# A change to a kernel

A Trainium2 kernel in raw Bass. Each change is traced through the code before it is run; then its result is given, and at the end why.

## The inputs

From the reference program:

~~~python
D_MODEL = 1024
BATCH = 1
SEQ = 128
DEPTH = 1
DEC_BATCH = 1
DEC_SEQ = 1024
PAST_LEN = 256
GRID_W = 64
A_HEADS = 4
A_HEAD_DIM = 64
A_WIDTH = A_HEADS * A_HEAD_DIM
CHUNK = 128
POOL_WINDOWS = (2, 4, 8, 16)
POOL_GROUP = 64
B_WIDTH = len(POOL_WINDOWS) * POOL_GROUP
C_HEADS = 8
QK_NOPE = 64
QK_ROPE = 32
V_DIM = 64
Q_LORA = 384
KV_LORA = 256
C_WIDTH = C_HEADS * V_DIM
MIX_WIDTH = A_WIDTH + B_WIDTH + C_WIDTH
ROPE_AXIS = QK_ROPE // 2
ROPE_THETA = 10000.0
Q_BLOCK = 128
ATTN_SCALE = (QK_NOPE + QK_ROPE) ** -0.5
OFF_U = 0
OFF_V = OFF_U + A_WIDTH
OFF_P = OFF_V + A_WIDTH
OFF_CQ = OFF_P + B_WIDTH
OFF_CKV = OFF_CQ + Q_LORA
OFF_KR = OFF_CKV + KV_LORA
PROJ_COLS = OFF_KR + QK_ROPE
N_EXPERTS = 16
EXPERT_FF = 1024
EC_CAPACITY = 2
NORM_EPS = 1e-6
kernel_name = "hybrid_diffusion_ec_mla_step"
_drawn_inputs = setup_inputs
def setup_inputs(seed: int = 0) -> dict:
    key = jax.random.key(seed)
    ks = jax.random.split(key, 26)
    f32 = jnp.float32
    def nrm(k, shape, scale):
        return jax.random.normal(k, shape, f32) * scale
    return {
        "x_prompt": nrm(ks[0], (BATCH, SEQ, D_MODEL), 1.0),
        "x_sample": nrm(ks[1], (DEC_BATCH, DEC_SEQ, D_MODEL), 1.0),
        "cache_ckv": nrm(ks[2], (DEC_BATCH, DEPTH, PAST_LEN, KV_LORA), 1.0),
        "cache_krope": nrm(ks[3], (DEC_BATCH, DEPTH, PAST_LEN, QK_ROPE), 1.0),
        "c": nrm(ks[4], (DEC_BATCH, D_MODEL), 1.0),
        "c_ctx": nrm(ks[5], (D_MODEL,), 1.0),
        "w_ada": nrm(ks[6], (DEPTH, D_MODEL, 6 * D_MODEL), 0.5 * D_MODEL ** -0.5),
        "b_ada": nrm(ks[7], (DEPTH, 6 * D_MODEL), 0.01),
        "norm1_g": 1.0 + nrm(ks[8], (DEPTH, D_MODEL), 0.05),
        "norm2_g": 1.0 + nrm(ks[9], (DEPTH, D_MODEL), 0.05),
        "w_in": nrm(ks[10], (DEPTH, D_MODEL, PROJ_COLS), D_MODEL ** -0.5),
        "w_s": nrm(ks[11], (DEPTH, A_HEADS, CHUNK, CHUNK), CHUNK ** -0.5),
        "b_s": 1.0 + nrm(ks[12], (DEPTH, A_HEADS, CHUNK), 0.1),
        "w_pool": nrm(ks[13], (DEPTH, len(POOL_WINDOWS), POOL_GROUP, POOL_GROUP), POOL_GROUP ** -0.5),
        "pool_scale": 1.0 + nrm(ks[14], (DEPTH, B_WIDTH), 0.1),
        "q_norm_g": 1.0 + nrm(ks[15], (DEPTH, Q_LORA), 0.05),
        "w_qb": nrm(ks[16], (DEPTH, Q_LORA, C_HEADS * (QK_NOPE + QK_ROPE)), Q_LORA ** -0.5),
        "kv_norm_g": 1.0 + nrm(ks[17], (DEPTH, KV_LORA), 0.05),
        "w_kvb": nrm(ks[18], (DEPTH, KV_LORA, C_HEADS * (QK_NOPE + V_DIM)), KV_LORA ** -0.5),
        "w_out": nrm(ks[19], (DEPTH, MIX_WIDTH, D_MODEL), MIX_WIDTH ** -0.5),
        "w_router": nrm(ks[20], (DEPTH, D_MODEL, N_EXPERTS), D_MODEL ** -0.5),
        "w_e1": nrm(ks[21], (DEPTH, N_EXPERTS, D_MODEL, EXPERT_FF), D_MODEL ** -0.5),
        "w_e3": nrm(ks[22], (DEPTH, N_EXPERTS, D_MODEL, EXPERT_FF), D_MODEL ** -0.5),
        "w_e2": nrm(ks[23], (DEPTH, N_EXPERTS, EXPERT_FF, D_MODEL), EXPERT_FF ** -0.5),
        "final_norm_g": 1.0 + nrm(ks[24], (D_MODEL,), 0.05),
    }
def setup_inputs(seed=0):
    import zlib
    import numpy as np
    out = dict(_drawn_inputs(seed))
    spreads = {}
    factors = {'cache_ckv': 8.0,
     'cache_krope': 8.0,
     'b_ada': 4.416,
     'norm2_g': 5.258,
     'b_s': 4.629,
     'pool_scale': 4.017,
     'q_norm_g': 8.0}
    for name, (base, spread) in spreads.items():
        noise = np.random.default_rng([zlib.crc32(name.encode()), seed]).standard_normal(out[name].shape)
        drawn = base * np.exp(spread * noise) if base else spread * noise
        out[name] = __import__('jax').numpy.asarray(drawn.astype(out[name].dtype))
    for name, factor in factors.items():
        out[name] = (out[name] * factor).astype(out[name].dtype)
    return out
~~~

## The kernel

This version passes the check below. Parts that the changes do not touch are left out, as marked.

~~~python
from contextlib import ExitStack
import numpy as np
import concourse.bass as bass
from concourse import mybir
ALU = mybir.AluOpType
ACT = mybir.ActivationFunctionType
F32 = mybir.dt.float32
U32 = mybir.dt.uint32
AX_X = mybir.AxisListType.X
P = 128
D = 1024
KD = D // P
NS, NPR = 1024, 128
T = NS + NPR
NT = T // P
GROUPS = [(0, 512), (512, 512), (1024, 128)]
GTILES = [range(0, 4), range(4, 8), range(8, 9)]
PAST = 256
KEYS = NS + PAST
# ... lines 20 to 25 left out
NE = 16
CAPS, CAPP = 2 * NS // NE, 2 * NPR // NE
CAP = CAPS + CAPP
PSLOTS = NE * CAPP
YPT = 5120
# ... lines 31 to 33 left out
FLAT_AT = [PAD, PAD + 512, NS + 3 * PAD]
RING = 6
LAST = NT - 1
HALVED = NT - 2
R_TILES = (range(0, 4), range(4, 5), range(5, 6), range(6, 7), range(7, 8), range(8, 9))
PROMPT_GROUP = 5
QUICK = 2
PICKED = T + 1124
# ... lines 42 to 47 left out
        for n, at in ((NS, FLAT_AT[0]), (NPR, FLAT_AT[2])):
# ... lines 49 to 95 left out
def build(nc, x_prompt, x_sample, cache_ckv, cache_krope, c, c_ctx, w_ada, b_ada, norm1_g, norm2_g,
# ... lines 97 to 103 left out
    with ctx:
# ... lines 105 to 108 left out
        ps = ctx.enter_context(nc.psum_tensor("ps", [P, 8, 512], F32))
        bank = [ps[:, b, :] for b in range(8)]
# ... lines 111 to 154 left out
        x2n_p = view(hreg, 8192, D)
        y_rows = [view(hreg, s * D, D) for s in range(2)]
        x2_p = view(hreg, 2048, D)
        pick_p = view(hreg, 3072, PSLOTS)
        pick_gate = view(hreg, 3328, PSLOTS)
        pick_gate_T = view(hreg, 3584, 2, P)
        diag_idx = view(hreg, 3840, PSLOTS)
# ... lines 162 to 164 left out
        diag_gate = view(hreg, 7168, PSLOTS)
# ... lines 166 to 171 left out
        xpT = view(hreg, YPT, KD, PSLOTS)
# ... lines 173 to 181 left out
        aff_p = view(creg, 768, P)
# ... lines 183 to 193 left out
        top_val = view(creg, T + 836, CAP)
# ... lines 195 to 197 left out
        flip_sb = view(creg, PICKED + 96, 3 * P + 1 + NS // P)
        earlier = flip_sb[:, P + 1:2 * P + 1]
# ... lines 200 to 202 left out
        ident, ones = const[:, 0:P], const[:, P:2 * P]
# ... lines 204 to 206 left out
        modT = sb("modT", [P, 2, 48])
        gain1 = sb("gain1", [P, 2, KD])
        gain2 = sb("gain2", [P, 2, KD])
# ... lines 210 to 222 left out
        list_idx = sb("list_idx", [48, CAP], U32)
# ... lines 224 to 272 left out
        rows_mm, rows_out, back_mm, aff_out = (sem(s) for s in ("rows_mm", "rows_out", "back_mm", "aff_out"))
# ... lines 274 to 277 left out
        diag_ok, row_mm, onehot_ok, xp_mm, xp_ok, turn_mm, pgt_ok = (sem(s) for s in (
            "diag_ok", "row_mm", "onehot_ok", "xp_mm", "xp_ok", "turn_mm", "pgt_ok"))
        gated_ok = sem("gated_ok")
# ... lines 281 to 441 left out
        def _(pe):
# ... lines 443 to 459 left out
            for n, job in enumerate(JOBS):
# ... lines 461 to 541 left out
                elif kind == "pool":
# ... lines 543 to 545 left out
                    gn, at = GROUPS[g][1], FLAT_AT[g]
# ... lines 547 to 591 left out
            def score(i, n, ch):
                t, j = divmod(n, 2)
                if n == 0:
                    pe.wait_ge(k_out, i * 3 + ch + 1)
                if n == 1 and ch == 0:
                    pe.wait_ge(q_out, i * 6 + 6)
                if n >= 2 and ch == 0:
                    pe.wait_ge(exp_ok, i * 18 + n - 1)
                if t < NT - 1:
                    k0, kn = ((0, 512), (512, 512), (1024, 256))[ch]
                else:
                    k0, kn = KEYS, NPR
                mm = pe.matmul(bank[3 * (n % 2) + ch][:, 0:kn], qT[:, j, t * P:(t + 1) * P], kT[:, j, k0:k0 + kn],
                               start=True, stop=True)
                if ch == 2 or t == NT - 1:
                    mm.then_inc(s_mm, 1)
# ... lines 608 to 623 left out
            def attend(i, fill):
                def bank_free(user):
                    at = MID_ORDER.index(user)
                    if at < 2:
                        pe.wait_ge(v_out, i * 3 + 2 + at)
                    elif MID_ORDER[at - 2][0] == "turn":
                        turn_out(pe, i, *MID_ORDER[at - 2][1:])
                    else:
                        pe.wait_ge(pv_out, i * NT + MID_ORDER[at - 2][1] + 1)
# ... lines 633 to 641 left out
                def weigh(t):
# ... lines 643 to 646 left out
                    for kt in range(10) if t < NT - 1 else range(10, 11):
                        if kt == 8:
                            turn_out(pe, i, 2 * t + 1, 2)
                        for j in range(2):
                            src = kt if t < NT - 1 else 0
                            mm = pe.matmul(pv_at(t)[64 * j:64 * j + 64, :], v_sb[:, kt, 64 * j:64 * j + 64],
                                           probT[:, 2 * (t % 2) + j, src * P:(src + 1) * P],
# ... lines 654 to 662 stand in the diff
                    turn(n - 2, 1)
                    turn(n - 2, 2)
# ... lines 665 to 672 stand in the diff
                score(i, 17, 0)
                fill(1)
                turn(14, 2)
# ... lines 676 to 686 left out
            def out_proj(x, ks=range(KD)):
                t, hf = divmod(x, 2)
                if ks[0] == 0:
                    if x == 0:
                        pe.wait_ge(w_out_in, 16)
                        evicted(pe, NUM[("pool", 1, 2)])
                    if hf == 0:
                        pe.wait_ge(pv_out, 3 * NT + t + 1)
                    if x >= 6:
                        pe.wait_ge(o_out, x - 1)
                    elif x >= 4:
                        pe.wait_ge(o_out, x - 3)
                for k in ks:
                    mm = pe.matmul(bank[o_bank(x)], mixT[:, k, t * P:(t + 1) * P],
                                   w_out_sb[:, k, hf * 512:(hf + 1) * 512], start=(k == 0), stop=(k == KD - 1))
                if ks[-1] == KD - 1:
                    mm.then_inc(o_mm, 1)
# ... lines 704 to 710 left out
            def h2_turn(t, hf):
                if t < HALVED:
                    pe.wait_ge(x2_ok, t + 1)
                else:
                    pe.wait_ge(x2_late, 2 * (t - HALVED) + hf + 1)
# ... lines 716 to 752 left out
            def shift_spread():
                pe.wait_ge(add_out, 1)
                for cnd in range(2):
                    mm = pe.matmul(bank[7][:, 288 + cnd * NE:288 + (cnd + 1) * NE],
                                   ident[0:2, cnd:cnd + 1].to_broadcast([2, P]), shift_rows[0:2, :], start=True, stop=True)
                mm.then_inc(add_mm, 1)
            def spread_rows(g):
                pe.wait_ge(prob_ok, g + 1)
                at = R_TILES[g][0]
# ... lines 762 to 768 stand in the diff
                                          prob_e[:, t, e:e + 1].to_broadcast([P, P]), ident)
# ... lines 770 to 776 stand in the diff
            def prompt_by_expert():
                pe.wait_ge(prob_ok, PROMPT_GROUP + 1)
                pe.wait_ge(ranked, 1)
# ... lines 780 to 799 stand in the diff
                for t in range(NS // P):
                    if t % 4 == 0:
                        pe.wait_ge(slots_ok, 2 * e + t // 4 + 1)
                    mm = pe.matmul(bank[QUICK_BANK[e]][:, 0:2], onehot[:, t, :], prob_e[:, t, e:NE + 1:NE - e],
                                   start=(t == 0), stop=(t == NS // P - 1))
                mm.then_inc(quick_mm, 1)
            out_proj(4)
# ... lines 807 to 812 left out
            out_proj(5, range(4, 6))
            by_token(0)
            out_proj(5, range(6, KD))
            h2_turn(1, 0)
            h2_turn(1, 1)
            out_proj(6, range(0, 4))
            logits(1)
            out_proj(6, range(4, KD))
# ... lines 821 to 839 stand in the diff
            h2_turn(7, 1)
            spread_rows(3)
            out_proj(16, range(3, 4))
            logits(7)
# ... lines 844 to 852 stand in the diff
            out_proj(17, range(7, KD))
            quick_list(0)
# ... lines 855 to 857 left out
            prompt_by_expert()
            prompt_rows()
# ... lines 860 to 865 stand in the diff
                pe.transpose(o[:, 0:CAPS], x_rows[b][:, k * P:(k + 1) * P], ident).then_inc(tr_mm, 1)
            def back(e, k, q):
                if k == 0:
                    pe.wait_ge(y_out, e * 8 + 8)
                pe.wait_ge(tr_out, q - 1)
# ... lines 871 to 878 stand in the diff
                pe.wait_ge(y_out, 8)
                for a, x in enumerate((list_val, list_idx_f)):
                    mm = pe.transpose(bank[4][:, a * NE:(a + 1) * NE], x[0:NE, :], ident[0:NE, 0:NE])
                mm.then_inc(flip_mm, 1)
            def flipped_lists():
                pe.wait_ge(turned_ok, 1)
                for a in range(2):
                    mm = pe.matmul(bank[5][32:32 + NE, a * P:(a + 1) * P], list_turned[:, a * NE:(a + 1) * NE],
                                   flip_sb[:, 0:P], start=True, stop=True)
                mm.then_inc(flip_mm, 1)
            def merged_lists():
# ... lines 890 to 893 left out
            def expert(half, b, first=False, final=False, lists=()):
                e = half * 2 + b
                pe.wait_ge(xp_put, e + 1)
                for f in range(8):
                    s = f // 4
                    if f % 4 == 0:
                        pe.wait_ge(w1_in[s], e * 16 + 16)
                        pe.wait_ge(w3_in[s], e * 16 + 16)
                    for w, o, freed in ((w1, bank[f % 2], silu_ok), (w3, bank[2 + f % 2], hid_ok)):
                        if not (first and f < 2):
                            pe.wait_ge(freed, e * 8 + f - 1)
                        for k in range(KD):
                            if f == 0 and w is w1 and k in (0, KD - 1):
                                pe.wait_ge(tr_out, e * 16 + (8 if first else 0) - (k == 0))
                            mm = pe.matmul(o[:, 0:CAP], w[s][:, k, (f % 4) * P:(f % 4 + 1) * P], xsT[b][:, k, :],
                                           start=(k == 0), stop=(k == KD - 1))
# ... lines 910 to 928 stand in the diff
                        if dm == 0 and f % 4 == 0:
                            pe.wait_ge(w2_in[f // 4], e * 16 + 16)
                        if dm == 0 and f in (0, 7):
                            pe.wait_ge(hid_ok, e * 8 + 7 + f // 7)
                        mm = pe.matmul(bank[4 + dm % 2][:, 0:CAP], w2[f // 4][:, f % 4, dm * P:(dm + 1) * P],
                                       hidT[:, f, :], start=(f == 0), stop=(f == 7))
                    mm.then_inc(y_mm, 1)
            pe.wait_ge(lg_out, NT)
# ... lines 937 to 945 stand in the diff
            with pe.Fori(1, NE // 2 - 1) as i2:
                expert(i2, 1)
                expert(i2 + 1, 0)
            expert(NE // 2 - 1, 1, final=True)
            for n in range(KD):
                back(NE - 1, n, NE * 16 - 8 + n)
                half = n // 4
                for k in (2 * n - 8 * half, 2 * n - 8 * half + 1):
                    mm = pe.transpose(bank[2 * half + k // 4][:, k % 4 * P:(k % 4 + 1) * P],
                                      ypT[:, k, half * P:(half + 1) * P], ident)
                if k == KD - 1:
                    mm.then_inc(yp_mm, 1)
            for half in range(2):
                pe.wait_ge(yp_out, half + 1)
# ... lines 960 to 964 left out
        def _(act):
# ... lines 966 to 978 left out
            for n, job in enumerate(JOBS):
                kind = job[0]
                o = bank[n % 8]
                if kind in ("ckv", "cq"):
                    g0, gn = GROUPS[job[2]]
                    src = ckvT if kind == "ckv" else cqT
                    at = g0 if job[2] < 2 or kind == "cq" else KEYS
# ... lines 986 to 992 left out
                    act.activation(sq[:, squares % 4, 0:gn], src[:, job[1], at:at + gn], ACT.Square).then_inc(sq_ok, 1)
# ... lines 994 to 1007 left out
                elif kind == "va":
                    if job[1] == 0:
                        act.wait_ge(gain_ok, 1)
                        evicted(act, NUM[("h", 2, KD - 1)])
                        for g, (x, w) in enumerate(GROUPS):
                            for k in range(1, KD, 2):
                                a = act.activation(hT[:, k, x:x + w], hT[:, k, x:x + w], ACT.Identity,
                                                   bias=modT[:, g // 2, k:k + 1], scale=gain1[:, g // 2, k:k + 1])
# ... lines 1016 to 1021 left out
                elif kind == "pool":
                    g0, gn = GROUPS[job[2]]
                    a = act.activation(mixT[:, 2 + job[1], g0:g0 + gn], o[:, 0:gn], ACT.Copy,
                                       scale=vT[:, V_PS + job[1]:V_PS + job[1] + 1])
# ... lines 1026 to 1084 left out
            def rows_evict(g):
                a, z = R_TILES[g][0] * P, (R_TILES[g][-1] + 1) * P
                for e in range(QUICK) if g < 4 else (1,):
                    act.wait_ge(rows_mm, 2 * g + e + 1)
                    act.activation(rank_rows[:, e, a:z], bank[ROWS_BANK[e]][:, 0:z - a], ACT.Copy).then_inc(rows_out, 1)
# ... lines 1090 to 1097 left out
            def x2_scale(p):
                act.wait_ge(rec2_ok, p + 1)
                act.activation(x2n_of(p), x2_of(p), ACT.Copy, scale=rs_x[:, p:p + 1]).then_inc(x2n_ok, 1)
            def half_square(t, hf):
                if hf == 0:
                    if t < LAST:
                        act.wait_ge(xn_st[t % 2], 16 * (t // 2))
                    else:
                        act.wait_ge(var2_ok, HALVED + 1)
                act.wait_ge(x2_late, 2 * (t - HALVED) + hf + 1)
                cols = slice(hf * 512, hf * 512 + 512)
# ... lines 1109 to 1128 left out
            act.activation(stat[0:1, 27:28], ones[0:1, 0:1], ACT.Exp)
# ... lines 1130 to 1132 left out
            act.activation(stat[32:33, 27:28], ones[32:33, 0:1], ACT.Sqrt)
            half_square(8, 0)
            h2_evict(8, 0)
            half_square(8, 1)
            h2_evict(8, 1)
            x2_root(8)
# ... lines 1139 to 1149 stand in the diff
                    act.wait_ge(rows_landed[n], 32)
                elif n == LATE:
                    act.wait_ge(tr_out, NE * 16)
# ... lines 1153 to 1156 left out
                act.activation(fin_squares[n % 2], rows, ACT.Square, accum_out=ss).then_inc(fss_ok, 1)
# ... lines 1158 to 1161 left out
            def expert(e, first=False, final=False):
                for f in range(8):
                    act.wait_ge(h_mm, e * 16 + 2 * f + 1)
# ... lines 1165 to 1173 stand in the diff
                    act.activation(yT[:, dm, :], bank[4 + dm % 2][:, 0:CAPS], ACT.Copy,
                                   scale=modT[:, 0, 40 + dm:41 + dm])
                    act.activation(hreg[:, bass.ds(e * CAPP + YPT + dm * PSLOTS, CAPP)],
                                   bank[4 + dm % 2][:, CAPS:CAP], ACT.Copy,
                                   scale=modT[:, 1, 40 + dm:41 + dm]).then_inc(y_out, 1)
                    if final:
                        if dm > 0:
                            fin_sqrt(dm - 1)
                        fin_square(dm)
            expert(0, first=True)
# ... lines 1184 to 1187 left out
            for half in range(2):
                act.wait_ge(yp_mm, half + 1)
# ... lines 1190 to 1197 left out
        def _(dve):
            steps = [0]
            def then(ins):
                steps[0] += 1
                ins.then_inc(dve_step, 1)
# ... lines 1203 to 1207 left out
            def fold_wq(i, ks=range(3)):
                dve.wait_ge(wq_in, i * 16 + 16)
                for k in ks:
# ... lines 1211 to 1215 left out
                    for s in range(2):
                        ins = dve.tensor_scalar(dst[:, :, :, s, :], src[:, :, :, 1 - s, :], g, None, ALU.mult)
                if ks[-1] == 2:
                    ins.then_inc(wq_ok, 1)
            normed = 0
            for n, job in enumerate(JOBS):
# ... lines 1222 to 1228 left out
                elif kind == "w_s":
                    dve.tensor_copy(wsT[:].rearrange("p h q -> p (h q)"), o).then_inc(out_d, 1)
                    dve.wait_ge(ssx_ok, 3)
                    dve.tensor_scalar(rs_x, ss_x, 1.0 / D, EPS, ALU.mult, ALU.add).then_inc(var_ok, 1)
# ... lines 1233 to 1235 left out
                    for t in range(NT):
                        dve.tensor_scalar(x_sb[:, t, :], x_sb[:, t, :], rx[:, t:t + 1], None,
                                          ALU.mult).then_inc(xn_ok, 1)
# ... lines 1239 to 1243 left out
                elif kind == "mod":
                    r = job[1]
                    v = o.rearrange("p (j g c) -> p g j c", j=4, g=4)
                    for cnd in range(2):
                        ins = dve.tensor_copy(modT[:, cnd, 16 * r:16 * r + 16].rearrange("p (g j) -> p g j", g=4),
                                              v[:, :, :, cnd])
                    ins.then_inc(out_d, 1)
                    if r in (0, 2):
                        evicted(dve, n)
                        gain, at, vn = (gain1, 8, V_N1) if r == 0 else (gain2, 32, V_N2)
                        for cnd in range(2):
                            ins = dve.scalar_tensor_tensor(out=gain[:, cnd, :], in0=modT[:, cnd, at:at + 8], scalar=1.0,
                                                           in1=vT[:, vn:vn + 8], op0=ALU.add, op1=ALU.mult)
                        ins.then_inc(gain_ok, 1)
                    if r == 0:
                        dve.wait_ge(gain_ok, 1)
                        evicted(dve, NUM[("h", 2, KD - 2)])
                        for g, (x, w) in enumerate(GROUPS):
                            for k in range(0, KD, 2):
                                ins = dve.tensor_scalar(hT[:, k, x:x + w], hT[:, k, x:x + w],
                                                        gain1[:, g // 2, k:k + 1], modT[:, g // 2, k:k + 1],
                                                        ALU.mult, ALU.add)
                            ins.then_inc(mod_h_d, 1)
# ... lines 1267 to 1272 left out
                elif kind == "pin":
                    m, g = job[1], job[2]
                    gn = GROUPS[g][1]
                    if (m, g) == (0, 0):
# ... lines 1277 to 1280 left out
                        for s in range(2):
                            ins = dve.tensor_copy(dst[:, :, :, s, :], src[:, :, :, 1 - s, :])
                        ins.then_inc(wrot_ok, 1)
                    dve.tensor_copy(pin[:, m, FLAT_AT[g]:FLAT_AT[g] + gn], o[:, 0:gn]).then_inc(out_d, 1)
                elif kind == "ckv":
                    g0, gn = GROUPS[job[2]]
                    at = g0 if job[2] < 2 else KEYS
                    dve.tensor_copy(ckvT[:, job[1], at:at + gn], o[:, 0:gn]).then_inc(out_d, 1)
# ... lines 1289 to 1291 left out
                elif kind in ("sskv", "ssq"):
# ... lines 1293 to 1297 left out
                    dve.tensor_scalar(r, o[:, 0:gn], 1.0 / width, EPS, ALU.mult, ALU.add).then_inc(nvar_ok, 1)
# ... lines 1299 to 1302 left out
                    if kind == "sskv":
                        at = g0 if g < 2 else KEYS
                        for m in range(2):
                            ins = dve.scalar_tensor_tensor(out=ckvT[:, m, at:at + gn], in0=ckvT[:, m, at:at + gn],
                                                           scalar=vT[:, V_KN + m:V_KN + m + 1], in1=r,
                                                           op0=ALU.mult, op1=ALU.mult)
                        ins.then_inc(out_d, 1)
                    else:
                        dve.wait_ge(rope_in, 32)
                        dve.tensor_tensor(q_mul[:, g0:g0 + gn], q_mul[:, g0:g0 + gn], r, ALU.mult).then_inc(out_d, 1)
                elif kind == "kr":
                    g0, gn = GROUPS[job[1]]
                    at = g0 if job[1] < 2 else KEYS
# ... lines 1316 to 1323 left out
                    dve.tensor_tensor(kT[64:128, 1, at:at + gn], tmp, main, ALU.add).then_inc(out_d, 1)
                elif kind == "gate":
# ... lines 1326 to 1336 left out
                    dve.tensor_tensor(mixT[:, m, g0:g0 + gn], mixT[:, m, g0:g0 + gn], tmp, ALU.mult).then_inc(out_d, 1)
# ... lines 1338 to 1411 left out
            def routing_tables():
# ... lines 1413 to 1415 left out
                for cnd in range(2):
                    ins = dve.tensor_tensor(w_rs[:, cnd, :, :], w_r[:], gain2[:, cnd, :].unsqueeze(2).to_broadcast([P, KD, 32]),
# ... lines 1418 to 1424 left out
            def o_evict(x):
# ... lines 1426 to 1431 left out
                dve.tensor_tensor(x2_of(t)[:, hf * 512:(hf + 1) * 512], bank[o_bank(x)],
                                  g1_rows[:, t // LAST, hf * 512:(hf + 1) * 512], ALU.mult).then_inc(o_out, 1)
# ... lines 1434 to 1440 left out
            def half_add(t, hf):
# ... lines 1442 to 1447 left out
                cols = slice(hf * 512, hf * 512 + 512)
                dve.tensor_tensor(x2_of(t)[:, cols], x2_of(t)[:, cols], again_of(t)[:, cols], ALU.add).then_inc(x2_late, 1)
            def mean2(p):
                dve.wait_ge(ss2_ok, p + 1)
                dve.tensor_scalar(rs_x[:, p:p + 1], ss_x[:, p:p + 1], 1.0 / D, EPS, ALU.mult, ALU.add).then_inc(var2_ok, 1)
            def half_mean(t):
                dve.wait_ge(ss_half, 2 * (t - HALVED) + 2)
                routed(dve.tensor_tensor(ss_x[:, t:t + 1], ss2[:, 0:1], ss2[:, 1:2], ALU.add))
                dve.tensor_scalar(rs_x[:, t:t + 1], ss_x[:, t:t + 1], 1.0 / D, EPS, ALU.mult,
                                  ALU.add).then_inc(var2_ok, 1)
            def norm2(p):
                dve.wait_ge(sqrt2_ok, p + 1)
                dve.reciprocal(rs_x[:, p:p + 1], rs_x[:, p:p + 1]).then_inc(rec2_ok, 1)
# ... lines 1461 to 1463 left out
            def by_token(t):
                dve.wait_ge(tok_mm, t + 1)
                dve.wait_ge(rec2_ok, t + 1)
                dve.scalar_tensor_tensor(out=logit[:, t, :], in0=bank[7][:, t * NE:(t + 1) * NE], scalar=rs_x[:, t:t + 1],
                                         in1=shift_add[:, t // LAST, :], op0=ALU.mult, op1=ALU.add).then_inc(tok_out, 1)
            done = [0]
            def routed(ins):
                done[0] += 1
                ins.then_inc(r_step, 1)
                dve.wait_ge(r_step, done[0])
# ... lines 1474 to 1480 left out
            def normalised(g):
                a, z = R_TILES[g][0], R_TILES[g][-1] + 1
                dve.wait_ge(r_exp, g + 1)
                routed(dve.tensor_reduce(r_stat[:, 1, a:z], prob_e[:, a:z, 0:NE], AX_X, ALU.add))
                routed(dve.reciprocal(r_stat[:, 2, a:z], r_stat[:, 1, a:z]))
                dve.tensor_tensor(prob_e[:, a:z, 0:NE], prob_e[:, a:z, 0:NE],
                                  r_stat[:, 2, a:z].unsqueeze(2).to_broadcast([P, z - a, NE]),
                                  ALU.mult).then_inc(prob_ok, 1)
# ... lines 1489 to 1508 left out
            def counted(e, g):
                a, z = R_TILES[g][0], R_TILES[g][-1] + 1
                own = rank_rows[:, e, a * P:z * P]
                if (e, g) == (0, 4):
                    dve.wait_ge(rows_mm, 9)
                    own = bank[ROWS_BANK[0]][:, 0:P]
                else:
                    dve.wait_ge(rows_out, 2 * g + e + (g < 4))
                for t in range(a):
                    above(e, t, own, ALU.is_gt, a - 1)
                for t in R_TILES[g]:
                    at = (t - a) * P
                    if t:
                        above(e, t, rank_rows[:, e, 0:t * P], ALU.is_ge, 1)
                    above(e, t, own[:, at:], ALU.is_gt, 0)
                    ties(e, t, own[:, at:at + P])
# ... lines 1525 to 1528 left out
            def slots(e):
                n = NS // P // 2
                for half in range(2):
                    tiles = slice(half * n, half * n + n)
                    dve.tensor_tensor(onehot[:, tiles, :], slot_row.unsqueeze(1).to_broadcast([P, n, P]),
                                      rank[:, e, tiles].unsqueeze(2).to_broadcast([P, n, P]),
                                      ALU.is_equal).then_inc(slots_ok, 1)
# ... lines 1536 to 1541 left out
            def probs_out(half):
                r = 32 * half
                dve.wait_ge(back_mm, half + 1)
                dve.tensor_copy(aff[r:r + NE, :], bank[ROWS_BANK[1]][0:NE, :]).then_inc(aff_out, 1)
            def pick(vals, idx, rows, n, last):
                for r in n:
                    v = vals[:, 8 * r:8 * r + 8]
                    routed(dve.max(v, rows))
                    ins = dve.max_index(idx[:, 8 * r:8 * r + 8], v, rows)
                    if r < last:
                        ins = dve.match_replace(rows, v, rows, -1.0)
# ... lines 1553 to 1560 stand in the diff
                                            src[0:NE, CAPS:CAP].unsqueeze(1).to_broadcast([NE, NE, CAPP]),
# ... lines 1562 to 1576 stand in the diff
            logits_out(0)
            mean2(1)
            norm2(1)
# ... lines 1580 to 1583 left out
            norm2(2)
            o_evict(6)
            by_token(1)
            logits_out(2)
            by_token(2)
            o_evict(7)
# ... lines 1590 to 1614 stand in the diff
            by_token(7)
            shifted(4)
            normalised(4)
            o_evict(16)
            half_add(8, 0)
            counted(0, 4)
# ... lines 1621 to 1634 left out
            def gathered(b, k, q):
                dve.wait_ge(tr_mm, q + 1)
                dve.tensor_scalar(xsT[b][:, k, 0:CAPS], bank[6 + k % 2][:, 0:CAPS], gain2[:, 0, k:k + 1],
                                  modT[:, 0, 24 + k:25 + k], ALU.mult, ALU.add).then_inc(tr_out, 1)
            def back(e, b, k, q, first=False, last=False):
# ... lines 1640 to 1643 left out
                if last:
                    if k == 0:
                        dve.wait_ge(late_in, 16)
                    dve.scalar_tensor_tensor(out=y_rows[b][:, k * P:(k + 1) * P], in0=o[:, 0:P],
                                             scalar=picked[:, e:e + 1], in1=y_rows[1 - b][:, k * P:(k + 1) * P],
                                             op0=ALU.mult, op1=ALU.add).then_inc(tr_out, 1)
                    return
                dve.tensor_scalar(y_rows[b][:, k * P:(k + 1) * P], o[:, 0:P],
                                  creg[:, bass.ds(PICKED + e, 1)], None, ALU.mult).then_inc(tr_out, 1)
            def expert(e, b, unscattered=False, final=False, lists=()):
                for f in range(8):
                    dve.wait_ge(silu_ok, e * 8 + f + 1)
                    dve.wait_ge(h_mm, e * 16 + 2 * f + 2)
                    dve.tensor_tensor(hidT[:, f, :], bank[2 + f % 2][:, 0:CAP], silu_h[:, f % 2, :],
# ... lines 1658 to 1665 stand in the diff
            def hidden(e, f):
                dve.wait_ge(silu_ok, e * 8 + f + 1)
                dve.wait_ge(h_mm, e * 16 + 2 * f + 2)
                dve.tensor_tensor(hidT[:, f, :], bank[2 + f % 2][:, 0:CAP], silu_h[:, f % 2, :],
                                  ALU.mult).then_inc(hid_ok, 1)
            def sample_picks(rounds):
                pick(list_val[0:48, :], list_idx[0:48, :], aff[0:48, :], rounds, CAPS // 8 - 1)
            def half_lists():
                routed(dve.tensor_copy(list_idx_f[0:48, :], list_idx[0:48, 0:CAPS]))
                dve.tensor_scalar(list_idx_f[32:48, :], list_idx_f[32:48, :], float(NS // 2), None,
                                  ALU.add).then_inc(list_ok, 1)
            def turned_lists():
                dve.wait_ge(flip_mm, 1)
                dve.tensor_copy(list_turned, bank[4][:, 0:2 * NE]).then_inc(turned_ok, 1)
            def merged_lists():
# ... lines 1681 to 1686 left out
                dve.tensor_tensor(top_val[last, 0:CAPS], first_v, last_v, ALU.max)
                routed(dve.tensor_tensor(diff, first_i, last_i, ALU.subtract))
                routed(dve.tensor_tensor(diff, diff, mask, ALU.mult))
                dve.tensor_tensor(top_idx_f[last, 0:CAPS], diff, last_i, ALU.add).then_inc(merged, 1)
            def picks_out():
                dve.wait_ge(picks_mm, 1)
                dve.tensor_copy(picked[:, QUICK:NE], bank[4][:, QUICK:NE])
# ... lines 1694 to 1700 stand in the diff
                hidden(0, f)
                if f == 2:
                    ranks(1)
# ... lines 1704 to 1719 stand in the diff
                expert(i2 * 2 + 2, 0)
            expert(NE - 1, 1, final=True)
            def fin_var(n):
                _, ss, rs = fin_sets[n]
                dve.wait_ge(fss_ok, n + 1)
                dve.tensor_scalar(rs, ss, 1.0 / D, EPS, ALU.mult, ALU.add).then_inc(fvar_ok, 1)
            def fin_scale(n):
                rows, ss, rs = fin_sets[n]
# ... lines 1728 to 1730 left out
                dve.scalar_tensor_tensor(out=rows, in0=rows, scalar=ss, in1=final_row,
                                         op0=ALU.mult, op1=ALU.mult).then_inc(fin_ok, 1)
# ... lines 1733 to 1750 left out
        def _(pool):
            steps = [0]
            def then(ins):
                steps[0] += 1
                ins.then_inc(pool_step, 1)
# ... lines 1756 to 1775 left out
            for t in range(HALVED):
                pool.wait_ge(o_out, 2 * t + 2)
                pool.wait_ge(xa_in[t % 2], 16 * (t // 2 + 1))
                rows = x2_of(t)
                pool.tensor_tensor(rows, rows, x_again[t % 2], ALU.add).then_inc(x2_ok, 1)
# ... lines 1781 to 1789 left out
            def put_prompt(e):
                pool.tensor_copy(xsT[e % 2][:, :, CAPS:CAP], xpT[:, :, e * CAPP:(e + 1) * CAPP]).then_inc(xp_put, 1)
# ... lines 1792 to 1805 left out
            pool.wait_ge(xp_ok, 1)
# ... lines 1807 to 1832 left out
ACT_TURNS = [(n, ch) for n in range(18) for ch in range(3 if n < 16 else 1) if (n, ch) not in DVE_TURNS]
MID_ORDER = [u for n in range(0, 14, 2) for u in [("weigh", (n - 2) // 2)][:n // 2]
             + [("turn", m, ch) for m in (n, n + 1) for ch in range(3)]]
# ... lines 1836 to 1844 stand in the diff
        'w_e1', 'w_e3', 'w_e2', 'final_norm_g']
_OUTS = [(1, NPR, D), (1, NS, D), (1, 1, NPR, KVL), (1, 1, NPR, ROPE)]
def kernel(**inputs):
# ... lines 1848 to 1860 left out
~~~

## The check

Each version is built for the chip and then run in the instruction-level simulator with its race detector on. The run must end, and the outputs must be finite and agree with the reference within bounds. A version can fail by a data race, a semaphore race, a deadlock, NaN or inf, wrong values, a read of memory that it has not written, or a refusal by the build. The simulator fills memory that was never written with NaN and refuses most reads of bytes that still belong to an earlier tile.

## Change 1, to the kernel above

~~~diff
--- before.py
+++ after.py
@@ -654,9 +654,9 @@
                                            start=(kt in (0, 10)), stop=(kt in (9, 10)))
                     mm.then_inc(pv_mm, 1)
                 for n in range(2, 16, 2):
+                    score(i, n, 0)
                     if n >= 4:
                         weigh((n - 4) // 2)
-                    score(i, n, 0)
                     score(i, n, 1)
                     turn(n - 2, 0)
                     score(i, n, 2)
@@ -665,8 +665,8 @@
                     for ch in range(3):
                         score(i, n + 1, ch)
                         turn(n - 1, ch)
+                score(i, 16, 0)
                 weigh(6)
-                score(i, 16, 0)
                 fill(0)
                 turn(14, 0)
                 turn(14, 1)
@@ -762,7 +762,7 @@
                 for e in range(QUICK):
                     if g:
                         pe.wait_ge(rows_out, 2 * g + e - 1)
-                    if g == 2 and e == 1:
+                    if g == 3 and e == 1:
                         pe.wait_ge(aff_out, 1)
                     for t in R_TILES[g]:
                         mm = pe.transpose(bank[ROWS_BANK[e]][:, (t - at) * P:(t - at + 1) * P],
@@ -770,7 +770,7 @@
                     mm.then_inc(rows_mm, 1)
             def sample_by_expert(half):
                 pe.wait_ge(prob_ok, (1, 5)[half])
-                pe.wait_ge(rows_out, (4, 9)[half])
+                pe.wait_ge(rows_out, (6, 9)[half])
                 for t in range(4 * half, 4 * half + 4):
                     mm = pe.transpose(bank[ROWS_BANK[1]][0:NE, t % 4 * P:(t % 4 + 1) * P], prob_e[:, t, 0:NE], ident)
                 mm.then_inc(back_mm, 1)
@@ -780,20 +780,25 @@
                 pe.transpose(bank[3][0:NE, 0:P], prob_e[:, LAST, 0:NE], ident).then_inc(back_mm, 1)
             def prompt_rows():
                 pe.wait_ge(diag_ok, 1)
-                for a, x in enumerate((diag_idx, diag_gate)):
-                    mm = pe.matmul(bank[3][:, a * PSLOTS:(a + 1) * PSLOTS], ones[0:NE, :], x[0:NE, :], start=True, stop=True)
-                mm.then_inc(row_mm, 1)
-            def prompt_features(k):
-                if k == 0:
+                for half in range(2):
+                    if half:
+                        pe.wait_ge(aff_out, 2)
+                    for a, x in enumerate((diag_idx, diag_gate)):
+                        mm = pe.matmul(bank[ROWS_BANK[half]][:, a * P:(a + 1) * P], ones[0:NE, :],
+                                       x[0:NE, half * P:(half + 1) * P], start=True, stop=True)
+                    mm.then_inc(row_mm, 1)
+            def prompt_features(half, k):
+                if half == 0 and k == 0:
                     pe.wait_ge(onehot_ok, 1)
                     pe.wait_ge(x2n_ok, NT)
                     pe.wait_ge(o_out, 2 * NT)
                     pe.wait_ge(quick_ok, 1)
-                elif k == 4:
+                elif half == 1 and k == 0:
+                    pe.wait_ge(onehot_ok, 2)
                     pe.wait_ge(h2_out, 2 * NT)
-                mm = pe.matmul(bank[XP_BANK[k // 2]][:, k % 2 * PSLOTS:(k % 2 + 1) * PSLOTS],
-                               x2n_p[:, k * P:(k + 1) * P], pick_p, start=True, stop=True)
-                if k % 2:
+                mm = pe.matmul(bank[XP_BANK[half][k // 4]][:, k % 4 * P:(k % 4 + 1) * P],
+                               x2n_p[:, k * P:(k + 1) * P], pick_p[:, half * P:(half + 1) * P], start=True, stop=True)
+                if k % 4 == 3:
                     mm.then_inc(xp_mm, 1)
             def quick_list(e):
                 pe.wait_ge(lg_out, NT) if e else pe.wait_ge(o_out, 2 * LAST + 1)
@@ -821,19 +826,19 @@
             by_token(1)
             for p in range(3, 8):
                 if p > 3:
-                    out_proj(2 * p, range(0, 4))
-                    if p > 4:
-                        spread_rows(p - 5)
-                    out_proj(2 * p, range(4, KD))
+                    out_proj(2 * p)
                 h2_turn(p - 1, 0)
                 h2_turn(p - 1, 1)
-                out_proj(2 * p + 1, range(0, 4))
+                out_proj(2 * p + 1, range(0, 1))
+                if p > 4:
+                    spread_rows(p - 5)
+                if p == HALVED:
+                    sample_by_expert(0)
+                out_proj(2 * p + 1, range(1, 4))
                 logits(p - 1)
                 out_proj(2 * p + 1, range(4, 6))
                 by_token(p - 1)
                 out_proj(2 * p + 1, range(6, KD))
-                if p == 6:
-                    sample_by_expert(0)
             out_proj(16, range(0, 1))
             h2_turn(7, 0)
             out_proj(16, range(1, 3))
@@ -844,9 +849,9 @@
             out_proj(16, range(4, 6))
             by_token(7)
             out_proj(16, range(6, KD))
-            out_proj(17, range(0, 1))
+            out_proj(17, range(0, 2))
             spread_rows(4)
-            out_proj(17, range(1, 5))
+            out_proj(17, range(2, 5))
             h2_turn(8, 0)
             out_proj(17, range(5, 7))
             sample_by_expert(1)
@@ -860,6 +865,8 @@
             def gathered(half, b, k, q, first=False):
                 if k == 0:
                     pe.wait_ge(rows_in[b], half * 16 + 16)
+                    if b == 1:
+                        pe.wait_ge(pgt_ok, 1)
                 if not (first and k < 2):
                     pe.wait_ge(tr_out, q - 1)
                 o = bank[6 + k % 2]
@@ -871,8 +878,9 @@
                 o = bank[6 + k % 2]
                 pe.transpose(o[:, 0:P], yT[:, k, :], ident).then_inc(tr_mm, 1)
             def gate_turned():
+                pe.wait_ge(gated_ok, 2)
                 for half in range(2):
-                    mm = pe.transpose(bank[5][:, half * P:(half + 1) * P], pick_gate[:, half * P:(half + 1) * P], ident)
+                    mm = pe.transpose(bank[7][:, half * P:(half + 1) * P], pick_gate[:, half * P:(half + 1) * P], ident)
                 mm.then_inc(turn_mm, 1)
             def half_lists():
                 pe.wait_ge(list_ok, 1)
@@ -910,19 +918,22 @@
                         mm.then_inc(h_mm, 1)
                     for k in (() if first else (2 * f, 2 * f + 1) if final and f < 4 else () if final else (f,)):
                         back(e - 1, k, e * 16 + k)
-                    if first and f == 1:
+                    if first and f == 0:
+                        for k in range(KD):
+                            prompt_features(1, k)
+                    if first and f == 2:
                         gate_turned()
                     if first and f == 3:
                         quick_list(1)
-                    if lists and f in (1, 3, 5):
-                        lists[f // 2]()
+                    if lists and f in (2, 4, 6):
+                        lists[f // 2 - 1]()
                 if lists:
                     pe.wait_ge(picks_ok, 1)
                 for dm in range(8):
                     if not final:
                         gathered(half + b, 1 - b, dm, e * 16 + 8 + dm)
-                    if first and dm == 1:
-                        pe.wait_ge(pgt_ok, 1)
+                    if first and dm == 0:
+                        pe.wait_ge(xp_ok, 2)
                     if not (first and dm < 2):
                         pe.wait_ge(y_out, e * 8 + dm - 1)
                     for f in range(8):
@@ -937,9 +948,9 @@
             pe.wait_ge(tok_out, NT)
             for k in range(KD):
                 gathered(0, 0, k, k, first=True)
-                prompt_features(k)
+                prompt_features(0, k)
             pe.wait_ge(xp_ok, 1)
-            pe.wait_ge(aff_out, 2)
+            pe.wait_ge(gated_ok, 2)
             expert(0, 0, first=True)
             expert(0, 1, lists=(half_lists, flipped_lists, merged_lists))
             expert(1, 0)
@@ -1139,11 +1150,14 @@
             act.activation(stat[64:65, 27:28], ones[64:65, 0:1], ACT.Exp)
             x2_scale(8)
             router_exp(5)
-            for k in range(KD):
-                act.wait_ge(xp_mm, k // 2 + 1)
-                ins = act.activation(xpT[:, k, :], bank[XP_BANK[k // 2]][:, k % 2 * PSLOTS:(k % 2 + 1) * PSLOTS],
-                                     ACT.Identity, bias=modT[:, 1, 24 + k:25 + k], scale=gain2[:, 1, k:k + 1])
-            ins.then_inc(xp_ok, 1)
+            def features_out(half):
+                slots_of = slice(half * P, half * P + P)
+                for k in range(KD):
+                    act.wait_ge(xp_mm, 2 * half + k // 4 + 1)
+                    ins = act.activation(xpT[:, k, slots_of], bank[XP_BANK[half][k // 4]][:, k % 4 * P:(k % 4 + 1) * P],
+                                         ACT.Identity, bias=modT[:, 1, 24 + k:25 + k], scale=gain2[:, 1, k:k + 1])
+                ins.then_inc(xp_ok, 1)
+            features_out(0)
             def fin_square(n):
                 rows, ss, _ = fin_sets[n]
                 if n < LATE:
@@ -1165,9 +1179,11 @@
                     if not (first and f < 2):
                         act.wait_ge(hid_ok, e * 8 + f - 1)
                     act.activation(silu_h[:, f % 2, :], bank[f % 2][:, 0:CAP], ACT.Silu).then_inc(silu_ok, 1)
-                    if first and f == 2:
+                    if first and f == 1:
+                        features_out(1)
+                    if first and f == 3:
                         act.wait_ge(turn_mm, 1)
-                        act.activation(pick_gate_T, bank[5][:, 0:2 * P].rearrange("p (h t) -> p h t", h=2),
+                        act.activation(pick_gate_T, bank[7][:, 0:2 * P].rearrange("p (h t) -> p h t", h=2),
                                        ACT.Copy).then_inc(pgt_ok, 1)
                 for dm in range(8):
                     act.wait_ge(y_mm, e * 8 + dm + 1)
@@ -1553,8 +1569,13 @@
                     routed(ins)
             def prompt_diagonals():
                 dve.wait_ge(back_mm, 3)
-                routed(dve.tensor_copy(aff_p[0:NE, :], bank[3][0:NE, 0:P]))
-                pick(top_val[0:NE, CAPS:CAP], list_idx[0:NE, CAPS:CAP], aff_p[0:NE, :], range(2), 1)
+                rows = bank[3][0:NE, 0:P]
+                first, second = (slice(CAPS + 8 * r, CAPS + 8 * r + 8) for r in range(2))
+                routed(dve.max(top_val[0:NE, first], rows))
+                dve.match_replace(aff_p[0:NE, :], top_val[0:NE, first], rows, -1.0)
+                routed(dve.max_index(list_idx[0:NE, first], top_val[0:NE, first], rows))
+                routed(dve.max(top_val[0:NE, second], aff_p[0:NE, :]))
+                routed(dve.max_index(list_idx[0:NE, second], top_val[0:NE, second], aff_p[0:NE, :]))
                 routed(dve.tensor_copy(top_idx_f[0:NE, CAPS:CAP], list_idx[0:NE, CAPS:CAP]))
                 for out, src in ((diag_idx, top_idx_f), (diag_gate, top_val)):
                     ins = dve.tensor_tensor(out[0:NE, :].rearrange("p (e s) -> p e s", e=NE),
@@ -1562,15 +1583,20 @@
                                             ident[0:NE, 0:NE].unsqueeze(2).to_broadcast([NE, NE, CAPP]), ALU.mult)
                 ins.then_inc(diag_ok, 1)
             def prompt_picks():
-                dve.wait_ge(row_mm, 1)
-                dve.tensor_scalar(pick_p, bank[3][:, 0:PSLOTS], flip_sb[:, P:P + 1], None,
-                                  ALU.is_equal).then_inc(onehot_ok, 1)
-                dve.wait_ge(onehot_ok, 1)
-                dve.tensor_tensor(pick_gate, pick_p, bank[3][:, PSLOTS:2 * PSLOTS], ALU.mult).then_inc(gated_ok, 1)
+                for half in range(2):
+                    cols = slice(half * P, half * P + P)
+                    dve.wait_ge(row_mm, half + 1)
+                    dve.tensor_scalar(pick_p[:, cols], bank[ROWS_BANK[half]][:, 0:P], flip_sb[:, P:P + 1], None,
+                                      ALU.is_equal).then_inc(onehot_ok, 1)
+                for half in range(2):
+                    cols = slice(half * P, half * P + P)
+                    dve.wait_ge(onehot_ok, half + 1)
+                    dve.tensor_tensor(pick_gate[:, cols], pick_p[:, cols], bank[ROWS_BANK[half]][:, P:2 * P],
+                                      ALU.mult).then_inc(gated_ok, 1)
             mean2(0)
-            norm2(0)
             dve.wait_ge(add_mm, 1)
             dve.tensor_copy(shift_rows[0:2, :], bank[7][0:2, 256:256 + NE]).then_inc(add_out, 1)
+            norm2(0)
             o_evict(4)
             dve.wait_ge(add_mm, 2)
             dve.tensor_copy(shift_add.rearrange("p c e -> p (c e)"), bank[7][:, 288:288 + 2 * NE]).then_inc(add_out, 1)
@@ -1590,25 +1616,25 @@
             for p in range(4, 8):
                 if p > 4:
                     normalised(p - 5)
-                if p == HALVED:
-                    probs_out(0)
                 mean2(p - 1)
                 norm2(p - 1)
                 o_evict(2 * p)
                 if p == HALVED:
                     half_add(7, 0)
-                if p > 4:
-                    counted(0, p - 5)
+                if p > 5:
+                    counted(1, p - 6)
                 logits_out(p - 1)
                 by_token(p - 1)
                 shifted(p - 4)
+                if p == HALVED:
+                    probs_out(0)
                 o_evict(2 * p + 1)
                 if p == HALVED:
                     half_add(7, 1)
-                if p in (5, 6):
-                    counted(1, p - 5)
-            normalised(3)
-            half_mean(7)
+                    normalised(3)
+                    half_mean(7)
+                if p > 4:
+                    counted(0, p - 5)
             logits_out(7)
             norm2(7)
             counted(0, 3)
@@ -1658,8 +1684,8 @@
                                       ALU.mult).then_inc(hid_ok, 1)
                     for k in ((2 * f, 2 * f + 1) if final and f < 4 else () if final else (f,)):
                         back(e - 1, 1 - b, k, e * 16 + k, first=unscattered)
-                    if lists and f in (1, 3, 5):
-                        lists[f // 2]()
+                    if lists and f in LIST_STEPS:
+                        lists[LIST_STEPS.index(f)]()
                 for dm in range(8):
                     if not final:
                         gathered(1 - b, dm, e * 16 + 8 + dm)
@@ -1694,7 +1720,6 @@
                 dve.tensor_copy(pick_s[:, QUICK:NE], bank[4][:, NE + QUICK:2 * NE]).then_inc(picks_ok, 1)
             for k in range(KD):
                 gathered(0, k, k)
-            at = 0
             for f in range(8):
                 if f < 3:
                     counted(1, f + 2)
@@ -1704,16 +1729,15 @@
                     slots(1)
                 elif f == 3:
                     quick_out(1)
-                n = (0, 0, 0, 2, 2, 2, 2, 2)[f]
-                sample_picks(range(at, at + n))
-                at += n
+                elif f > 3:
+                    sample_picks(range(2 * f - 8, 2 * f - 6))
             for dm in range(8):
                 gathered(1, dm, 8 + dm)
-                if at < CAPS // 8:
-                    sample_picks(range(at, at + 1))
-                    at += 1
-            half_lists()
-            expert(1, 1, unscattered=True, lists=(turned_lists, merged_lists, picks_out))
+                if dm % 2:
+                    sample_picks(range(8 + dm // 2, 9 + dm // 2))
+            sample_picks(range(12, 14))
+            expert(1, 1, unscattered=True, lists=(lambda: sample_picks(range(14, 16)), half_lists, turned_lists,
+                                                  merged_lists, picks_out))
             expert(2, 0, unscattered=True)
             with dve.Fori(1, NE // 2 - 1) as i2:
                 expert(i2 * 2 + 1, 1)
@@ -1836,9 +1860,10 @@
 MID_ORDER += [("weigh", 6)] + [("turn", n, ch) for n in (14, 15) for ch in range(3)]
 MID_ORDER += [("turn", 16, 0), ("turn", 17, 0), ("weigh", 7), ("weigh", 8)]
 MID_BANK = {u: 6 + at % 2 for at, u in enumerate(MID_ORDER)}
-XP_BANK = (1, 2, 4, 5)
+LIST_STEPS = (0, 1, 2, 4, 6)
+XP_BANK = ((1, 2), (4, 5))
 ROWS_BANK = (3, 0)
-QUICK_BANK = (1, 4)
+QUICK_BANK = (1, 6)
 LAST_SQ = {2 * g + 1: ("sskv", g) for g in range(3)} | {6 + 3 * g + 2: ("ssq", g) for g in range(3)}
 _INS = ['x_prompt', 'x_sample', 'cache_ckv', 'cache_krope', 'c', 'c_ctx', 'w_ada', 'b_ada', 'norm1_g', 'norm2_g',
         'w_in', 'w_s', 'b_s', 'w_pool', 'pool_scale', 'q_norm_g', 'w_qb', 'kv_norm_g', 'w_kvb', 'w_out', 'w_router',
~~~

### Trace

1. Hunks in order.
- Attention: `score(i, n, 0)` moves ahead of `weigh`, and `score(i, 16, 0)` ahead of `weigh(6)` (score banks 0 and 3, weigh banks 6 and 7).
- `spread_rows`: the `aff_out` wait moves from g 2 to g 3. `sample_by_expert(0)` now waits `rows_out` 6.
- `prompt_rows` and `prompt_features` split into halves: banks 3 and 0, `XP_BANK` ((1,2),(4,5)), `row_mm`, `xp_mm`.
- PE router loop: spreads move into `out_proj(2p+1)`, and `sample_by_expert(0)` into p=7.
- `gathered` waits `pgt_ok`. `gate_turned` moves to bank 7, and `quick_list(1)` to bank 6.
- PE expert 0: features half 1 at f=0, gate at f=2, `xp_ok` 2 at dm=0. `lists` move to f 2, 4, 6.
- ACT: `features_out(half)`, with half 1 after silu f=1; the gate copy follows f=3.
- DVE: `prompt_diagonals`, `prompt_picks`, router order, pick rounds, `LIST_STEPS`.

2. Attention. Can a score overwrite something that `weigh` needs? For n=4, `score(i,4,0)` writes bank 0 and waits `exp_ok` i*18+3. `weigh(0)` uses `MID_BANK`, banks 6 or 7. The score's own wait guards its bank, and `MID_ORDER` concerns only turns and weighs, whose relative order is kept. For n=16 the score waits `exp_ok` i*18+15. That needs the exp of row 14, scored in the loop before, and nothing in `weigh(6)`. Closed.

3. Bank 0 in the router. Both `spread_rows(g)`, e=1, and `sample_by_expert` use it. PE at p=5,6,7 spreads g=0,1,2; then at p=7 it runs `sample_by_expert(0)`. Evictions after g=2 total 2*3=6, so `rows_out` 6 frees bank 0. `probs_out(0)` reads it and gives `aff_out` 1, and the next user, g=3 e=1, waits for that. `spread_rows(4)` keeps its own `rows_out` wait, and `sample_by_expert(1)` waits `rows_out` 9: 8 for g 0 to 3, plus 1. Closed.

4. Does PE stall at p=7? `sample_by_expert(0)` needs ACT's evictions of g=2. ACT's loop order is left out. The old DVE ran `counted(0,2)`, waiting `rows_out` 5, before `logits_out(6)` and `shifted(3)`, so ACT's e=0 eviction of g=2 could not stand behind `router_exp(3)`; e=1 follows immediately in `rows_evict`. The spread's other prerequisites on DVE are `prob_ok` 3, from `normalised(2)` at the head of DVE's p=7, and out_proj's `o_out` 14, meaning x up to 13. Both are earlier on DVE. The bank waits inside `h2_turn` are left out. DVE `probs_out(0)` waits `back_mm` 1 before `o_evict(15)`, and PE issues the sample transposes inside out_proj(15), which waits only `o_out` 14. No cycle in print.

5. Counting order on DVE. `counted(0,·)` gets g=0,1,2 at the ends of p=5,6,7, then 3 and 4. `counted(1,·)` gets 0,1 at p=6,7 and 2,3,4 at f=0,1,2. For (1,1) the wait is 2+1+1=4, met by PE's spread at p=6. For (0,2) it is 5. `normalised(3)` needs `r_exp` 4 after `shifted(3)`, which precedes it in that trip. `norm2(0)` after the first `add_out` releases PE earlier. Closed.

6. `prompt_diagonals`. Max reads bank 3 and is awaited; `match_replace` writes `aff_p` without an increment; `max_index` reads the untouched PSUM rows and is awaited. Is the second max's read of `aff_p` ordered? The awaited `max_index` stands behind `match_replace` on DVE, whose queue the Trainium skill's PSUM page gives as strict FIFO, while its VectorE page warns that the DRAIN alone is no fence but one intervening DVE op removes the staleness. Here both an intervening op and its semaphore stand between. Two rounds give 16 entries, and `second` covers CAPS+8 to CAPS+16. The first indices come from the original rows, the second from rows with the first eight replaced; the values are those of `pick`. Each instruction has at most one tensor from PSUM. Closed.

7. `prompt_rows`. Half 0 writes bank 3 after `diag_ok`, which follows the last read of bank 3. Half 1 writes bank 0 after `aff_out` 2. `prompt_picks` waits `row_mm` 1 and 2, filling `pick_p` columns 0:128 and 128:256, then reads gates from columns 128:256 of each bank. The diagonal slices 0:128 and 128:256 cover PSLOTS=256. Could DVE sit in `prompt_picks` waiting `row_mm` 2 while `probs_out(1)` stands behind it? That would be a deadlock. The lines giving the DVE order (1621 to 1634) are left out, so this stays open; PE issues `sample_by_expert(1)` well before `prompt_by_expert`.

8. Features. Half 0 fills banks 1 and 2 with four 128-column blocks each, 512 fp32, and gives `xp_mm` 1 and 2. ACT waits 2*half+k//4+1: 1,2 then 3,4. Half 0 waits `o_out` 18 and `quick_ok` 1 for those banks. Half 1 writes banks 4 and 5 after `onehot_ok` 2 and `h2_out` 18. The dm loop waits `xp_ok` 2 before using banks 4 and 5. Experts use banks 0 to 3 only after `xp_ok` 1 and `gated_ok` 2. Closed.

9. Progress in expert 0. PE f=0 runs features half 1 with inputs already promised; ACT then does silu 0, silu 1 and `features_out(1)`, the last waiting `xp_mm` 3 and 4. PE at f=2 waits `silu_ok` 1, and gate transposes follow. ACT's gate copy after silu 3 waits `turn_mm` 1, issued before f=3. PE's `quick_list(1)` at f=3 waits `slots_ok` 4 from DVE's f=2 work, whose `hidden(0,2)` needs already issued matmuls. No cycle.

10. xpT half 1 is written late, while Pool shows only `pool.wait_ge(xp_ok, 1)`. Does `put_prompt(8)` read too early? It reads columns 128:144. Xs buffer 0 for expert 8 can be refilled only once expert 6 has used it, and PE has by then passed `xp_ok` 2 in expert 0. Pool's exact waits are left out. `ypT` shares these bytes: `hreg` at `YPT`. ACT writes column block 0 only after its own `features_out(1)`. Later blocks are overwritten at expert e, after `put_prompt(e)` fed that expert through `xp_put`. Closed as far as printed.

11. `x2n_p` (8192 to 9216) and `pick_p` (3072 to 3328) now live into expert 0's f=0. The printed neighbours are y_rows 0 to 2048, x2_p, pick_gate, pick_gate_T, diag_idx, xpT 5120 to 7168 and diag_gate to 7424; none overlaps. Views at 162 to 181 are left out.

12. Banks 6 and 7. The first gathers end by `tr_out` 8, waited at f=0. Gate uses bank 7 at f=2 and quick list bank 6 at f=3. `gathered(...,b=1)` at dm=0 waits `pgt_ok` 1, freeing bank 7. Bank 6's read by `quick_out(1)` precedes the row gather that raises `rows_in[1]`, since that gather needs the expert's indices. `pgt_ok` stays at 1, so loop trips pass. Closed.

13. Picks: f=4..7 give rounds 0 to 7; odd dm 8,9,10,11; then 12,13; expert 1 f=0 gives 14,15. Total 16, each once. `half_lists` at DVE f=1 precedes PE's list transpose at f=2; turned at DVE f=2 waits `flip_mm` 1. PE's flip at f=4 waits `turned_ok`; DVE merges at f=4, and PE and DVE finish at f=6. PE f=3 and f=4 need only `hid_ok` of f=1 and f=2, both ahead of `turned_lists` and `merged_lists`. Five callables match five `LIST_STEPS`. Closed.

14. Forecast: no printed fault. The riskiest new access is bank 0 by `prompt_rows` half 1, closed by `pe.wait_ge(aff_out, 2)`. The residual risks are the unseen position of `probs_out(1)` on DVE (a deadlock) and unseen views over `x2n_p` (a race). A pass is the likelier outcome.

Verdict before the run: it passes the check (chance of passing: 75 in 100).

### Result

The version passed the check. It also gave the right result on a Trainium2 chip.

## Why change 1 passed

A near version failed with a data race:

~~~text
PsumBankConflict: PSUM bank conflict (core 0): DVE READ(ps) and the earlier PE WRITE(ps) both use PSUM bank 3, partitions 0-31, and nothing orders them: the earlier instruction is PE instruction #2663 and engine DVE is only synchronized with PE instructions through #2661.
Prior Instruction I-2922 :  PE Matmult out=[dt.float32@ps_set+1920:[[4096, 128], [1, 128]]] in=[dt.float32@hreg_set+7296:[[9216, 16], [1, 128]], dt.float32@const_set+128:[[256, 16], [1, 128]]] start_tensor_calc=True stop_tensor_calc=True tile_size=(32, 128) tile_position=(0, 0)  update:S[row_mm]++1
[cut]
~~~

From that version to this one:

~~~diff
--- before.py
+++ after.py
@@ -782,6 +782,8 @@
                 pe.wait_ge(diag_ok, 1)
                 for half in range(2):
+                    if half:
+                        pe.wait_ge(aff_out, 2)
                     for a, x in enumerate((diag_idx, diag_gate)):
-                        mm = pe.matmul(bank[3][:, (2 * half + a) * P:(2 * half + a + 1) * P], ones[0:NE, :],
+                        mm = pe.matmul(bank[ROWS_BANK[half]][:, a * P:(a + 1) * P], ones[0:NE, :],
                                        x[0:NE, half * P:(half + 1) * P], start=True, stop=True)
                     mm.then_inc(row_mm, 1)
@@ -949,5 +951,5 @@
                 prompt_features(0, k)
             pe.wait_ge(xp_ok, 1)
-            pe.wait_ge(aff_out, 2)
+            pe.wait_ge(gated_ok, 2)
             expert(0, 0, first=True)
             expert(0, 1, lists=(half_lists, flipped_lists, merged_lists))
@@ -1585,10 +1587,10 @@
                     cols = slice(half * P, half * P + P)
                     dve.wait_ge(row_mm, half + 1)
-                    dve.tensor_scalar(pick_p[:, cols], bank[3][:, 2 * half * P:(2 * half + 1) * P], flip_sb[:, P:P + 1], None,
+                    dve.tensor_scalar(pick_p[:, cols], bank[ROWS_BANK[half]][:, 0:P], flip_sb[:, P:P + 1], None,
                                       ALU.is_equal).then_inc(onehot_ok, 1)
                 for half in range(2):
                     cols = slice(half * P, half * P + P)
                     dve.wait_ge(onehot_ok, half + 1)
-                    dve.tensor_tensor(pick_gate[:, cols], pick_p[:, cols], bank[3][:, (2 * half + 1) * P:(2 * half + 2) * P],
+                    dve.tensor_tensor(pick_gate[:, cols], pick_p[:, cols], bank[ROWS_BANK[half]][:, P:2 * P],
                                       ALU.mult).then_inc(gated_ok, 1)
             mean2(0)
~~~

The riskiest place is `prompt_rows`, now in two halves. After the first `row_mm`, DVE starts `tensor_scalar` on half 0 while PE is still issuing half 1, and no wait holds PE back for that read. The PSUM page's rule decides it: keep two engines apart by bank × quadrant, not by column. `bank[ROWS_BANK[half]]` puts half 0 in bank 3 and half 1 in bank 0, so the concurrent accesses never share a bank.

The near version kept both halves in bank 3. Its message names the matmul at `ps` element 1920, which is 3*512 + 384, the half 1, a=1 slice `(2 * half + a) * P`. Its input at `hreg` 7296 is `diag_gate` plus 128. DVE was synchronized only through an earlier PE instruction. The reader is likely half 0's `tensor_scalar`, released by `row_mm` 1; the message gives only DVE READ(ps).

Two waits before expert 0 change along with moving half 1 to bank 0. `pe.wait_ge(aff_out, 2)` follows `probs_out(1)`, the earlier reader of bank 0. `pe.wait_ge(gated_ok, 2)` holds expert 0, which writes banks 0 to 3, until `pick_gate` has read both banks. The effect of either line missing is not run.

The trace in hindsight. The forecast was right. Steps 7 and 8 decided it: bank 3 then bank 0, the `aff_out` 2 wait, and the `gated_ok` 2 guard. Neither says why the halves need two banks, the point the near version's run shows.

Step 1, "score banks 0 and 3": the moved calls have even n and ch 0, so `3*(n%2)+ch` is bank 0 alone.
Step 13, "need only `hid_ok`": PE f=3 and f=4 of expert 1 also wait `silu_ok` and, in `back`, `tr_out` 18 and 19, and f=4 the second weights. DVE's backs at f=1 and f=2 supply 18 and 19 before `turned_lists`, so the close holds.

Steps 4, 7, 10 and 11 rested on left-out lines. The pass settles step 7's deadlock doubt and, for the simulator, step 11's overlap doubt.

To carry over. When a PSUM result is split into halves signalled separately, check that the first half's reader does not share a bank and quadrant with the matmul still writing the second; disjoint columns do not help. For a newly borrowed bank, find the wait on its last reader and the one before its next writer.
